# A change to a kernel

A Trainium2 kernel in raw Bass. Each change is traced through the code before it is run; then its result is given, and at the end why.

## The inputs

From the reference program:

~~~python
D_MODEL = 1024
BATCH = 1
SEQ = 512
DEPTH = 2
GRID_W = 64
CTX_LEN = 256
HEAD_DIM = 128
N_Q_HEADS = 4
N_KV_HEADS = 2
ATTN_WIDTH = N_Q_HEADS * HEAD_DIM
KV_WIDTH = N_KV_HEADS * HEAD_DIM
CONV_WIDTH = D_MODEL - ATTN_WIDTH
SHORT_CONV_K = 3
IN_PROJ_WIDTH = ATTN_WIDTH + 2 * KV_WIDTH + 3 * CONV_WIDTH
PROJ_SPLITS = (ATTN_WIDTH,
               ATTN_WIDTH + KV_WIDTH,
               ATTN_WIDTH + 2 * KV_WIDTH,
               ATTN_WIDTH + 2 * KV_WIDTH + CONV_WIDTH,
               ATTN_WIDTH + 2 * KV_WIDTH + 2 * CONV_WIDTH)
Q_BLOCK = 128
ROPE_THETA = 10000.0
POOL_WINDOWS = (2, 4, 8, 16)
N_POOL_GROUPS = len(POOL_WINDOWS)
POOL_GROUP = D_MODEL // N_POOL_GROUPS
D_FF = 2816
FFN_CONV_K = 3
N_MOD = 6
EPS = 1e-6
N_EVEN = (DEPTH + 1) // 2
N_ODD = DEPTH // 2
kernel_name = "hybrid_gqa_shortconv_pool_convglu_dit"
_drawn_inputs = setup_inputs
def setup_inputs(seed: int = 0) -> dict:
    key = jax.random.key(seed)
    ks = jax.random.split(key, 24)
    f32 = jnp.float32
    nrm = lambda k, shape, s: jax.random.normal(k, shape, f32) * s
    d = D_MODEL
    return {
        "x": nrm(ks[0], (BATCH, SEQ, d), 1.0),
        "c": nrm(ks[1], (BATCH, d), 1.0),
        "ctx": nrm(ks[2], (BATCH, CTX_LEN, d), 1.0),
        "c_ctx": nrm(ks[3], (d,), 1.0),
        "ada_w": nrm(ks[4], (DEPTH, d, N_MOD * d), 0.5 * d ** -0.5),
        "ada_b": nrm(ks[5], (DEPTH, N_MOD * d), 0.02),
        "mix_norm": 1.0 + nrm(ks[6], (DEPTH, d), 0.02),
        "ffn_norm": 1.0 + nrm(ks[7], (DEPTH, d), 0.02),
        "even_w_in": nrm(ks[8], (N_EVEN, d, IN_PROJ_WIDTH), d ** -0.5),
        "even_q_gain": 1.0 + nrm(ks[9], (N_EVEN, HEAD_DIM), 0.02),
        "even_k_gain": 1.0 + nrm(ks[10], (N_EVEN, HEAD_DIM), 0.02),
        "even_conv_w": nrm(ks[11], (N_EVEN, SHORT_CONV_K, CONV_WIDTH), SHORT_CONV_K ** -0.5),
        "even_w_out": nrm(ks[12], (N_EVEN, ATTN_WIDTH + CONV_WIDTH, d), (ATTN_WIDTH + CONV_WIDTH) ** -0.5),
        "odd_pool_w": nrm(ks[13], (N_ODD, N_POOL_GROUPS, POOL_GROUP, POOL_GROUP), POOL_GROUP ** -0.5),
        "odd_pool_scale": 1.0 + nrm(ks[14], (N_ODD, d), 0.02),
        "ffn_w_up": nrm(ks[15], (DEPTH, d, 2 * D_FF), d ** -0.5),
        "ffn_conv_w": nrm(ks[16], (DEPTH, FFN_CONV_K, D_FF), FFN_CONV_K ** -0.5),
        "ffn_conv_b": nrm(ks[17], (DEPTH, D_FF), 0.02),
        "ffn_w_down": nrm(ks[18], (DEPTH, D_FF, d), D_FF ** -0.5),
    }
def setup_inputs(seed=0):
    import zlib
    import numpy as np
    out = dict(_drawn_inputs(seed))
    spreads = {}
    factors = {'ctx': 7.528,
     'c_ctx': 2.768,
     'mix_norm': 5.342,
     'ffn_norm': 34.449,
     'even_q_gain': 64.0,
     'even_k_gain': 64.0,
     'odd_pool_scale': 64.0,
     'ffn_conv_b': 50.305}
    for name, (base, spread) in spreads.items():
        noise = np.random.default_rng([zlib.crc32(name.encode()), seed]).standard_normal(out[name].shape)
        drawn = base * np.exp(spread * noise) if base else spread * noise
        out[name] = __import__('jax').numpy.asarray(drawn.astype(out[name].dtype))
    for name, factor in factors.items():
        out[name] = (out[name] * factor).astype(out[name].dtype)
    return out
~~~

## The kernel

This version passes the check below. Parts that the changes do not touch are left out, as marked.

~~~python
import numpy as np
import concourse.bass as bass
from concourse import mybir
from contextlib import ExitStack
from typing import NamedTuple
P = 128
D, SEQ, CTX = 1024, 512, 256
KT = D // P
TT = SEQ // P
HQ, HKV, HD = 4, 2, 128
KEYS = CTX + SEQ
JT = KEYS // P
# ... lines 13 to 22 left out
FFN_SLOTS = FT + 4 * len(PARTS)
FFN_N = [OUT0 + 4, OUT0 + 4 + FFN_SLOTS + 1]
POOL_N = OUT0 + 4 + FFN_SLOTS
# ... lines 26 to 29 left out
C_C, C_CC, C_ADAB, C_MIXN, C_FFNN, C_POOL, C_QG, C_KG, C_ECW = 0, 8, 16, 112, 128, 144, 152, 153, 154
C_ROWS = [128, 38, 88, 88]
SH1, SC1, G1, SH2, SC2, G2 = range(0, 48, 8)
# ... lines 33 to 72 left out
    return s
MIX = mixer_schedule()
T_USE = {u: i for i, u in enumerate(u for u in MIX if u[0] in ("ada", "tr") or u[0] in ("st", "rot") and u[1] >= 5)}
# ... lines 76 to 83 stand in the diff
ADA1 = 12
BY_POOL = (6, 7)
POOL_ORDER = BY_POOL + tuple(range(6))
# ... lines 87 to 95 left out
def slot_at(n0, i=0, u=0):
    g0 = last_gen(n0)
    return Slot(n0 + u + 2 * i, (n0 + u) % 2, (n0 + u) // 2 + i, g0 + u + 2 * i, (g0 + u) % 2, (g0 + u) // 2 + i)
def build(nc, x, c, ctx, c_ctx, ada_w, ada_b, mix_norm, ffn_norm, w_in, q_gain, k_gain, conv_w, w_out,
# ... lines 100 to 102 left out
    with ExitStack() as stack:
        def sb(name, shape, dt=f32):
            return stack.enter_context(nc.sbuf_tensor(name, shape, dt))
        def sem(name):
            return stack.enter_context(nc.semaphore(name))
        xT = sb("xT", [P, KT, SEQ])
# ... lines 109 to 113 left out
        w_raw = sb("w_raw", [P, 2, 2048])
        w_hi, w_lo = sb("w_hi", [P, 2, 2048], f32r), sb("w_lo", [P, 2, 2048], f32r)
        tmp = sb("tmp", [P, 6, SEQ])
# ... lines 117 to 121 left out
        ident, ones = sb("ident", [P, P]), sb("ones", [P, P])
        perm = gp[:, 0, 1:1 + P]
        col = sb("col", [P, 4 * P])
        mod = sb("mod", [P, 2, 48])
        modc = sb("modc", [P, 16])
        gain = sb("gain", [P, 5, KT])
        gainc = sb("gainc", [P, KT])
        silu_c = sb("silu_c", [P, 16])
# ... lines 130 to 135 stand in the diff
        ctxa_lo = h_lo[:, 4:8, :].rearrange("p a (b t) -> p (a b) t", b=2)
        ctx_t = [cb[:, :, :].rearrange("p a (b t) -> p (a b) t", b=2),
# ... lines 138 to 144 stand in the diff
        apads = [ada_flat[:, 0:WP], ada_flat[:, WP:2 * WP], tbl_flat[:, 0:WP], tbl_flat[:, WP:2 * WP]]
        dve_win = [ada_flat[:, 2 * WP:3 * WP], cb[:, :, :].rearrange("p a t -> p (a t)")[:, 0:WP]]
        pool_win = [tbl_flat[:, 2 * WP:3 * WP], acc[:, :, :].rearrange("p a t -> p (a t)")[:, 0:WP]]
        edge_counts = tbl_flat[:, 3 * WP:3 * WP + 16 * len(WINDOWS)].rearrange("p (g a t) -> p g a t", a=2, t=8)
        edge = small[:, :].rearrange("p (a t) -> p a t", t=8)
        pair = [stack.enter_context(nc.psum_tensor(f"pair{i}", [P, 2, SEQ], f32)) for i in range(2)]
        pS = stack.enter_context(nc.psum_tensor("pS", [P, 2, SEQ], f32))
        pT = stack.enter_context(nc.psum_tensor("pT", [P, SEQ], f32))
        pO = stack.enter_context(nc.psum_tensor("pO", [P, SEQ], f32))
        aux = [pS[:, 0, :], pS[:, 1, :], pO[:, :]]
        s_flat = pS[:, :, :].rearrange("p a t -> p (a t)")[:, 0:KEYS]
        const_loaded, rows_loaded, rope_loaded = sem("const_loaded"), sem("rows_loaded"), sem("rope_loaded")
        x_loaded = [sem(f"x_loaded{i}") for i in range(3)]
        w_loaded = [sem(f"w_loaded{i}") for i in range(2)]
        ada_loaded = [sem(f"ada_loaded{i}") for i in range(2)]
        count_loaded = sem("count_loaded")
        rows_zero, set_up = sem("rows_zero"), sem("set_up")
        mm_done = sem("mm_done")
        evac = [sem(f"evac{i}") for i in range(2)]
        ada_mm = sem("ada_mm")
        w_hi_done, w_split = sem("w_hi_done"), sem("w_split")
        w_quarter = sem("w_quarter")
        t_ready, t_read = sem("t_ready"), sem("t_read")
        aux_ready = sem("aux_ready")
        aux_read = [sem(f"aux_read{i}") for i in range(3)]
        prod_done = sem("prod_done")
        acc_done = sem("acc_done")
        ada_ready = sem("ada_ready")
        ada3_loaded, row_copied, ada_cols = sem("ada3_loaded"), sem("row_copied"), sem("ada_cols")
# ... lines 174 to 179 stand in the diff
        win_seq, win_summed = sem("win_seq"), sem("win_summed")
        qsq_ready, qn_ready, q_full, q_half, q_done = (
            sem("qsq_ready"), sem("qn_ready"), sem("q_full"), sem("q_half"), sem("q_done"))
        v_half = sem("v_half")
        s_ready, s_max, s_read, p_ready = sem("s_ready"), sem("s_max"), sem("s_read"), sem("p_ready")
        pt_half, pv_done, o_half, o_read = sem("pt_half"), sem("pv_done"), sem("o_half"), sem("o_read")
        cc_ready, y_half, cv_ready = sem("cc_ready"), sem("y_half"), sem("cv_ready")
        conv_ready, g_ready, hh_ready, h_ready = (
            sem("conv_ready"), sem("g_ready"), sem("hh_ready"), sem("h_ready"))
# ... lines 189 to 197 stand in the diff
        def bank_evacuated(g):
            return evac[g % 2], 2 * (g // 2)
        def pairs(eng, trips, body, unroll=False):
# ... lines 201 to 203 left out
            else:
                with eng.Fori(0, trips) as i:
# ... lines 206 to 210 left out
        def pooled(k):
            return sq[:, k % 2, :] if k in BY_POOL else gp[:, k % 2, 1:1 + SEQ]
        def window_sum(k, engine, places, link):
            src, lo_i, hi_i = apad(k), 0, WP
            for level in range(k // 2 + 1):
# ... lines 216 to 219 left out
                ins = engine.tensor_tensor(dst, src[:, lo_i - left:hi_i - left], src[:, lo_i + right:hi_i + right],
# ... lines 221 to 225 left out
        def q_raw(i):
            return tmp[:, 2 * (i % 3), :] if i < 5 else tbl[:, 2, :] if i == 5 else cb[:, 0, :]
        def q_sq(i):
            return tmp[:, 2 * (i % 3) + 1, :] if i < 5 else tbl[:, 3, :] if i == 5 else cb[:, 1, :]
# ... lines 230 to 237 left out
        def stat_bank(unit):
            return aux[AUX_USE[unit] % 3] if unit in AUX_USE else pT[:, :]
        def stat_ready(unit):
# ... lines 241 to 248 stand in the diff
        block = stack.enter_context(nc.Block())
        @block.sync
        def _(sp):
            sp.dma_start(ident[:], ident_d).then_inc(const_loaded, 16)
            sp.wait_ge(rows_zero, 1)
            stage_rows = acc[:, 0, :].rearrange("p (a b) -> p a b", a=4)
            def rows(t, r, src):
# ... lines 256 to 258 left out
            r = rows(0, 0, c.rearrange("a (k p) -> (a k) p", p=P))
            r = rows(0, r, c_ctx.rearrange("(k p) -> k p", p=P))
            r = rows(0, r, ada_b.rearrange("l (k p) -> (l k) p", p=P))
            rows(0, r, mix_norm.rearrange("l (k p) -> (l k) p", p=P))
            r = rows(1, 0, ffn_norm.rearrange("l (k p) -> (l k) p", p=P))
# ... lines 264 to 296 left out
            for n in range(OUT0 + 4):
                if n < 2:
                    sp.wait_ge(ada_mm, 6 + n)
                else:
                    sp.wait_ge(w_split, n - 1)
# ... lines 302 to 304 left out
            for l in range(2):
                n0 = FFN_N[l]
                up_v = w_up[l].rearrange("(k p) (g j n) -> p k g j n", p=P, g=2, j=FT)
                down_v = w_down[l].rearrange("(j p) (s n) -> p j s n", p=P, n=256)
                for j0, nk in PARTS:
                    def up(i):
                        for u in range(2):
                            s = slot_at(n0, i, u)
                            sp.wait_ge(w_split, s.n - 1)
# ... lines 314 to 318 left out
                    def down(i):
                        for u in range(2):
                            s = slot_at(n0, i, u)
                            sp.wait_ge(w_split, s.n - 1)
# ... lines 323 to 325 left out
                if l == 0:
                    sp.wait_ge(w_split, POOL_N - 1)
# ... lines 328 to 338 left out
        def _(pool):
# ... lines 340 to 344 left out
            def ada_sum(b, src, col_block, next_src, next_block, first=False):
                for q in range(4):
                    w = ada_raw[:, q % 2, :].rearrange("p (k n) -> p k n", k=2)
                    pool.wait_ge(ada_loaded[q % 2], 32 * b + 16 * (q // 2 + 1))
                    nc.gpsimd.tensor_tensor(w, w, silu_c[:, 2 * q:2 * q + 2].unsqueeze(2).to_broadcast([P, 2, SEQ]),
                                            ALU.mult).then_inc(prod_done, 1)
# ... lines 351 to 362 left out
                    if q < 2 or next_src is not None:
                        pool.wait_ge(acc_done, 7 * b + 2 * q + 1)
                        if q < 2:
# ... lines 366 to 374 stand in the diff
            ada_sum(ADA0 - 1, src0, ADA0 + 3, src1, 0)
            with pool.Fori(0, ADA1 - 1) as i:
# ... lines 377 to 380 left out
            def link(ins, last):
                if last:
                    ins.then_inc(win_summed, 1)
                else:
                    steps[0] += 1
                    ins.then_inc(win_seq, 1)
                    pool.wait_ge(win_seq, steps[0])
            for i, k in enumerate(BY_POOL):
                pool.wait_ge(pad_ready, i + 1)
# ... lines 390 to 401 stand in the diff
            def step(s, idx, k, nk, rhs_h, rhs_l, ready=None):
                if idx == 0:
                    pe.wait_ge(w_split, s.n + 1)
                    pe.wait_ge(evac[s.gr], 2 * s.gh)
                if ready is not None:
                    pe.wait_ge(*ready)
                for m in range(2):
                    at = k * 256 + m * P
                    ins = product(pair[s.gr][:, m, :], w_hi[:, s.r, at:at + P], w_lo[:, s.r, at:at + P],
                                  rhs_h, rhs_l, idx == 0, idx == nk - 1)
                if idx == nk - 1:
                    ins.then_inc(mm_done, 1)
# ... lines 414 to 416 left out
            for t in range(4):
                ins = nc.tensor.transpose(aux[0][:, t * P:(t + 1) * P], acc[:, 0, t * P:(t + 1) * P], ident[:])
            ins.then_inc(aux_ready, 1)
            def token_tile(i):
                pe.wait_ge(x_loaded[i % 3], 16 * (i // 3 + 1))
                if i >= TT:
                    pe.wait_ge(ctx_scaled, i - TT + 1)
                if i >= 2:
                    pe.wait_ge(*bank_evacuated(i))
                for kt in range(KT):
                    ins = nc.tensor.transpose(pair[i % 2][:, kt // 4, kt % 4 * P:(kt % 4 + 1) * P],
                                              stage[:, i % 3, kt * P:(kt + 1) * P], ident[:])
                ins.then_inc(mm_done, 1)
            def ada_rows(s):
# ... lines 431 to 436 left out
                for kk in range(4):
                    k = 4 * (s % 2) + kk
                    ins = nc.tensor.matmul(ada_row_bank[b % 2][0:2, :], silu_c[:, k:16:8],
                                           ada_slot[s % ADA_RING][:, kk * 512:(kk + 1) * 512],
                                           start=(k == 0), stop=(k == KT - 1))
                ins.then_inc(ada_mm, 1)
# ... lines 443 to 449 stand in the diff
                                              ident[0:2, 0:2])
                ins.then_inc(ada_cols, 1)
            for kind, i in START:
                if kind == "tokens":
                    token_tile(i)
# ... lines 455 to 465 stand in the diff
                    if k >= 6:
                        return
                    if k == 0:
                        pe.wait_ge(w_split, n + 1)
# ... lines 470 to 474 left out
                    for kt in range(KT):
# ... lines 476 to 478 left out
                        ins = product(dst, ah[:, kt, t], al[:, kt, t], w_hi[:, s.r, w], w_lo[:, s.r, w],
                                      kt == 0, kt == KT - 1)
                    if k in (3, 5):
                        ins.then_inc(mm_done, 1)
                elif n == 1:
                    lat = s._replace(g=7, gr=1, gh=3)
                    step(lat, k, k, KT, a_hi[:, k, :], a_lo[:, k, :])
                    if k == KT - 1:
                        pe.wait_ge(ctxa_ready, KT)
                        pe.wait_ge(*bank_evacuated(8))
                        for m in range(2):
                            for kt in range(KT):
                                at = kt * 256 + m * P
                                ins = product(pair[0][:, 0, m * CTX:(m + 1) * CTX], w_hi[:, s.r, at:at + P],
                                              w_lo[:, s.r, at:at + P], ctxa_hi[:, kt, :], ctxa_lo[:, kt, :],
                                              kt == 0, kt == KT - 1)
                        ins.then_inc(mm_done, 1)
# ... lines 496 to 503 left out
            def ada_reduce(b, use):
# ... lines 505 to 509 left out
                for i in range(4):
                    ins = nc.tensor.matmul(pT[:, i:i + 1], acc[:, 0, i * P:(i + 1) * P], ones[:, 0:1],
                                           start=True, stop=True)
                ins.then_inc(ada_ready, 1)
            for unit in MIX:
# ... lines 515 to 519 left out
                elif kind == "st":
# ... lines 521 to 523 left out
                    else:
                        pe.wait_ge(t_read, T_USE[unit])
                        nc.tensor.matmul(pT[:, :], ones[:], q_sq(unit[1]), start=True, stop=True).then_inc(t_ready, 1)
                elif kind == "rot":
                    if unit == ROTS[0]:
                        pe.wait_ge(rope_loaded, 32)
                    pe.wait_ge(qn_ready, ROTS.index(unit) + 1)
                    if unit in AUX_USE:
                        aux_wait(pe, AUX_USE[unit])
# ... lines 533 to 536 left out
                elif kind == "sc":
                    _, h, q = unit
                    su = SC_USE[unit]
# ... lines 540 to 546 stand in the diff
                        pe.wait_ge(q_done, 7)
                    qs = slice(h * SEQ + q * P, h * SEQ + (q + 1) * P)
                    k0 = HQ * SEQ + (h // 2) * KEYS
                    for at, n in ((0, SEQ), (SEQ, KEYS - SEQ)):
                        ks = slice(k0 + at, k0 + at + n)
                        ins = product(s_flat[:, at:at + n], qk_hi[:, qs], qk_lo[:, qs], qk_hi[:, ks], qk_lo[:, ks],
                                      True, True)
                    ins.then_inc(s_ready, 1)
                elif kind == "tr":
# ... lines 556 to 559 left out
                    for q in range(4):
                        ins = nc.tensor.transpose(pT[:, q * P:(q + 1) * P], p_t[:, q, j * P:(j + 1) * P], ident[:])
                    ins.then_inc(t_ready, 1)
                elif kind == "pv":
                    _, h, j = unit
                    pe.wait_ge(t_read, T_USE[("tr", h, j)] + 1)
                    if j == 0 and h:
                        pe.wait_ge(o_read, h)
# ... lines 568 to 575 stand in the diff
                for b in range(TT):
                    ins = nc.tensor.transpose(pT[:, b * P:(b + 1) * P],
                                              final_tiles[:, m % 4, b * P:(b + 1) * P], ident[:])
                ins.then_inc(t_ready, 1)
            for l in range(2):
                n0 = FFN_N[l]
                norm = 1 + 2 * l
                for part, (j0, nk) in enumerate(PARTS):
                    def up(i):
                        for u in range(2):
                            for k in range(KT):
                                step(slot_at(n0, i, u), k, k, KT, a_hi[:, k, :], a_lo[:, k, :],
                                     (a_ready, norm * KT + k + 1) if part == 0 and u == 0 else None)
# ... lines 589 to 591 left out
                    n0 += nk
                    q0 = l * FT + j0
                    last = l == 1 and part == 2
                    def down(i):
                        for u in range(2):
                            for k in range(nk):
                                step(slot_at(n0, i, u), k, k, nk, h_hi[:, k, :], h_lo[:, k, :],
# ... lines 599 to 601 left out
                                if last and k == 3 and 2 * i + u > 0:
                                    for v in range(2):
                                        out_transposes(2 * (2 * i + u - 1) + v)
# ... lines 605 to 612 stand in the diff
                        g = POOL_N + 8 + t
                        pe.wait_ge(*bank_evacuated(g))
                        for kk in range(2):
                            k = 2 * t + kk
                            pe.wait_ge(a_ready, 2 * KT + k + 1)
                            for m in range(2):
                                at = k * 256 + m * P
# ... lines 620 to 627 stand in the diff
        def _(act):
            def hi_of_slot(s):
                act.wait_ge(w_loaded[s.r], 32 * (W_BEFORE[s.r] + s.half + 2))
                act.wait_ge(mm_done, s.g + 1)
                nc.scalar.activation(w_hi[:, s.r, :], w_raw[:, s.r, :], ACT.Copy).then_inc(w_hi_done, 1)
            def hi_of_first(n):
                act.wait_ge(w_loaded[n], 32 * (W_BEFORE[n] + 1))
                nc.scalar.activation(w_hi[:, n, :], w_raw[:, n, :], ACT.Copy).then_inc(w_hi_done, 1)
            def hi_quarter(n, c):
# ... lines 637 to 640 left out
                nc.scalar.activation(w_hi[:, n % 2, part], w_raw[:, n % 2, part], ACT.Copy)\
                    .then_inc(w_hi_done if c == 3 else w_quarter, 1)
            def square(norm, k, final):
                act.wait_ge(*final)
                f = norm * KT + k
                if f >= 2:
                    act.wait_ge(ss_added, f - 1)
                nc.scalar.activation(sq[:, k % 2, :], xT[:, k, :], ACT.Square).then_inc(sq_ready, 1)
# ... lines 649 to 655 stand in the diff
                    act.wait_ge(n_ready, norm * KT + k + 1)
                    nc.scalar.activation(a_hi[:, k, :], nt[:, k % 2, :], ACT.Identity,
                                         bias=shift[:, k:k + 1]).then_inc(a_half, 1)
            act.wait_ge(aux_ready, 1)
            nc.scalar.activation(col[:, :], aux[0], ACT.Copy).then_inc(aux_read[0], 1)
            act.wait_ge(aux_read[0], 1)
# ... lines 662 to 676 left out
            for i in range(2):
                act.wait_ge(x_loaded[(TT + i) % 3], 32)
# ... lines 679 to 734 left out
            for unit in MIX:
# ... lines 736 to 740 left out
                elif kind == "st":
                    act.wait_ge(*stat_ready(unit))
                    nc.scalar.activation(q_sq(unit[1]), stat_bank(unit), ACT.Sqrt, bias=eps[:, 0:1],
                                         scale=1.0 / HD).then_inc(stat_read(unit)[0], 1)
# ... lines 745 to 766 left out
                elif kind == "cvc":
                    s = slot_at(5 + 3 * unit[1])
                    for v in range(2):
# ... lines 770 to 773 left out
                        nc.scalar.activation(cb[:, v, :], gp[:, v, 1:1 + SEQ], ACT.Copy,
                                             scale=col[:, C_ECW + 4 + ct:C_ECW + 5 + ct]).then_inc(cc_ready, 1)
# ... lines 776 to 781 left out
            def pad_row(i):
                k = POOL_ORDER[i]
                act.wait_ge(n_ready, 2 * KT + i + 1)
                if k in range(2, BY_POOL[0]):
                    act.wait_ge(pool_full, k - 1)
                nc.scalar.activation(apad(k)[:, PAD:PAD + SEQ], nt[:, i % 2, :], ACT.Identity,
                                     bias=mod[:, 1, SH1 + k:SH1 + k + 1]).then_inc(pad_ready, 1)
            for l in range(2):
                n0 = FFN_N[l]
                norm = 1 + 2 * l
# ... lines 792 to 796 left out
                for part, (j0, nk) in enumerate(PARTS):
                    q0 = l * FT + j0
                    def up(i):
                        for u in range(2):
# ... lines 801 to 803 left out
                            nc.scalar.activation(cb[:, v, :], pair[s.gr][:, 0, :], ACT.Identity,
                                                 bias=col[:, bass.ds(c_fcb(l) + jj, 1)],
                                                 scale=col[:, bass.ds(c_fcw(l, 1) + jj, 1)])
# ... lines 807 to 816 left out
                    def out_copy(m):
# ... lines 818 to 820 left out
                        nc.scalar.activation(tmp[:, m % 2, :], pT[:, :], ACT.Copy).then_inc(t_read, 1)
# ... lines 822 to 849 left out
        def _(dve):
            steps = [0]
            def chain(ins):
                steps[0] += 1
                ins.then_inc(dve_seq, 1)
                dve.wait_ge(dve_seq, steps[0])
            def lo(dst, full, hi):
                return nc.vector.tensor_tensor(dst, full, hi.bitcast(f32), ALU.subtract)
            def lo_of_slot(n, r):
                dve.wait_ge(w_hi_done, n + 1)
                lo(w_lo[:, r, :], w_raw[:, r, :], w_hi[:, r, :]).then_inc(w_split, 1)
            def lo_quarter(n, c):
                part = slice(c * 512, (c + 1) * 512)
                if c == 3:
                    dve.wait_ge(w_hi_done, n + 1)
                else:
                    dve.wait_ge(w_quarter, 3 * (n - 2) + c + 1)
                ins = lo(w_lo[:, n % 2, part], w_raw[:, n % 2, part], w_hi[:, n % 2, part])
                if c == 3:
                    ins.then_inc(w_split, 1)
            def lo_next(s):
                lo_of_slot(s.n + 2, s.r)
            def residual(dst, s, v, factor, old):
                if v == 0:
                    dve.wait_ge(mm_done, s.g + 1)
                nc.vector.scalar_tensor_tensor(out=dst, in0=pair[s.gr][:, v, :], scalar=factor, in1=old,
                                               op0=ALU.mult, op1=ALU.add).then_inc(evac[s.gr], 1)
            def add_square(norm, k):
                f = norm * KT + k
                dve.wait_ge(sq_ready, f + 1)
                if k == 0:
                    nc.vector.tensor_copy(ss, sq[:, 0, :]).then_inc(ss_added, 1)
                else:
# ... lines 883 to 902 stand in the diff
                    if k < KT:
# ... lines 904 to 910 stand in the diff
                                                     in1=col[:, gain_col:gain_col + 8], op0=ALU.add, op1=ALU.mult))
            def ada_columns(b, dst, bias):
                dve.wait_ge(ada_ready, b + 1)
                nc.vector.tensor_tensor(dst, pT[:, 0:4], bias, ALU.add).then_inc(t_read, 1)
            nc.vector.memset(acc[:, 0, :], 0.0).then_inc(rows_zero, 1)
            nc.vector.memset(ones[:, :], 1.0)
            nc.vector.memset(gp[:, :, :], 0.0)
            nc.vector.memset(eps[:, :], EPS).then_inc(set_up, 1)
# ... lines 919 to 928 left out
            chain(nc.vector.reciprocal(cstat[:, 2:4], cstat[:, 2:4]))
            for i in range(2):
                t = stage[:, (TT + i) % 3, :]
                nc.vector.tensor_scalar(t, t, cstat[:, 2 + i:3 + i], None, ALU.mult).then_inc(ctx_scaled, 1)
            for i in range(2):
                tokens_out(TT + i, ctx_t[1][:, :, i * P:(i + 1) * P])
# ... lines 935 to 937 left out
            lo_of_slot(0, 0)
            dve.wait_ge(ada_cols, 4)
            nc.vector.tensor_tensor(mod[:, 0, 0:16], aux[0][:, 0:32:2], col[:, C_ADAB:C_ADAB + 16], ALU.add)
            nc.vector.tensor_tensor(modc[:, :], aux[0][:, 1:32:2], col[:, C_ADAB:C_ADAB + 16], ALU.add)\
                .then_inc(mods_done, 1)
            dve.wait_ge(mods_done, 1)
# ... lines 944 to 950 stand in the diff
                    nc.vector.tensor_scalar(t, t, gainc[:, k:k + 1], modc[:, k:k + 1], ALU.mult, ALU.add)\
                        .then_inc(ctxa_full, 1)
# ... lines 953 to 956 left out
            def evac_in(n):
                s = slot_at(n)
                if n == 2:
                    for i, (g, b, j, inc) in enumerate(((9, 0, 2, 1), (9, 1, 4, 1), (10, 0, 0, 2))):
# ... lines 961 to 970 left out
                elif n in (6, 9):
                    dve.wait_ge(mm_done, s.g + 1)
                    for v in range(2):
                        nc.vector.tensor_tensor(cb[:, v, :], cb[:, v, :], pair[s.gr][:, v, :], ALU.mult)\
                            .then_inc(evac[s.gr], 1)
                elif n >= OUT0:
                    for v in range(2):
                        m = 2 * (n - OUT0) + v
                        residual(xT[:, m, :], s, v, mod[:, 0, G1 + m:G1 + m + 1], xT[:, m, :])
                    for v in range(2):
                        add_square(1, 2 * (n - OUT0) + v)
            for unit in MIX:
                kind = unit[0]
                if kind == "ada":
                    at = 16 + 4 * unit[1]
                    ada_columns(unit[1], mod[:, 0, at:at + 4], col[:, C_ADAB + at:C_ADAB + at + 4])
                elif kind == "ev":
                    evac_in(unit[1])
                elif kind == "sp":
                    lo_quarter(unit[1], unit[2])
                elif kind == "st":
                    i = unit[1]
                    dve.wait_ge(*stat_read(unit))
                    chain(nc.vector.reciprocal(q_sq(i), q_sq(i)))
                    g = C_KG if i in (2, 3, 4) else C_QG
                    nc.vector.scalar_tensor_tensor(out=q_raw(i), in0=q_raw(i), scalar=col[:, g:g + 1], in1=q_sq(i),
                                                   op0=ALU.mult, op1=ALU.mult)\
                        .then_inc(q_full if i == 2 else qn_ready, 1)
                elif kind == "rot":
                    i = unit[1]
                    dve.wait_ge(*stat_ready(unit))
                    nc.vector.tensor_tensor(q_sq(i), stat_bank(unit), tbl[:, 1, :], ALU.mult)\
                        .then_inc(stat_read(unit)[0], 1)
                    chain(nc.vector.tensor_tensor(q_raw(i), q_raw(i), tbl[:, 0, :], ALU.mult))
# ... lines 1005 to 1043 left out
            def window_mean(k):
                if k in BY_POOL:
                    dve.wait_ge(win_summed, k - BY_POOL[0] + 1)
                else:
                    dve.wait_ge(pad_ready, POOL_ORDER.index(k) + 1)
                    if k >= 2:
                        dve.wait_ge(a_ready, 2 * KT + k - 1)
                    window_sum(k, nc.vector, dve_win, lambda ins, last: chain(ins))
# ... lines 1052 to 1054 left out
                chain(nc.vector.tensor_tensor(edge, edges(row), edge_counts[:, k // 2], ALU.mult))
                chain(nc.vector.scalar_tensor_tensor(out=row, in0=row, scalar=1.0 / WINDOWS[k // 2], in1=ident_row,
                                                     op0=ALU.mult, op1=ALU.subtract))
                nc.vector.tensor_tensor(edges(row), edge, edges(ident_row), ALU.subtract).then_inc(pool_full, 1)
            def pool_scaled(i):
# ... lines 1060 to 1067 stand in the diff
            for l in range(2):
                n0 = FFN_N[l]
# ... lines 1070 to 1076 stand in the diff
                        for u in range(2):
                            s = slot_at(n0, i, u)
                            q, jj, v = q0 + u + 2 * i, j0 + u + 2 * i, (q0 + u) % 2
                            if l == 0 and u == 1:
                                b = j0 // 2 + i
                                ada_columns(ADA0 + b, mod[:, 1, bass.ds(4 * b, 4)],
                                            col[:, bass.ds(C_ADAB + 48 + 4 * b, 4)])
                            dve.wait_ge(*bank_done(s, 0))
                            nc.vector.scalar_tensor_tensor(
                                out=cb[:, v, :], in0=gp[:, v, 0:SEQ], scalar=col[:, bass.ds(c_fcw(l, 0) + jj, 1)],
                                in1=cb[:, v, :], op0=ALU.mult, op1=ALU.add).then_inc(tap_done, 1)
                            dve.wait_ge(tap_done, q + 1)
                            nc.vector.scalar_tensor_tensor(
                                out=cb[:, v, :], in0=gp[:, v, 2:2 + SEQ], scalar=col[:, bass.ds(c_fcw(l, 2) + jj, 1)],
                                in1=cb[:, v, :], op0=ALU.mult, op1=ALU.add).then_inc(conv_ready, 1)
# ... lines 1092 to 1124 left out
                if l == 0:
# ... lines 1126 to 1128 left out
                    gain_of(gain[:, 2, :], SC1, 1, C_MIXN + 8)
                    gain_of(gain[:, 3, :], SC2, 1, C_FFNN + 8)
                    chain(nc.vector.tensor_tensor(gain[:, 4, :], mod[:, 1, G1:G1 + 8], col[:, C_POOL:C_POOL + 8],
                                                  ALU.mult))
# ... lines 1133 to 1136 left out
                    for k in range(KT):
                        window_mean(k)
                        if k + 4 < KT:
                            pool_scaled(k + 4)
# ... lines 1141 to 1147 stand in the diff
                            m = 2 * t + v
                            residual(xT[:, m, :], s, v, gain[:, 4, m:m + 1], xT[:, m, :])
                        for v in range(2):
# ... lines 1151 to 1154 left out
def shape_constants():
    f = np.float32
    ident = np.eye(P, dtype=f)
    perm = ident[np.arange(P) ^ (HD // 4)]
# ... lines 1159 to 1168 left out
    return {"ident": ident, "perm": perm, "rope": rope, "edge_counts": np.ascontiguousarray(np.tile(inv, (P, 1)))}
# ... lines 1170 to 1185 left out
~~~

## The check

Each version is built for the chip and then run in the instruction-level simulator with its race detector on. The run must end, and the outputs must be finite and agree with the reference within bounds. A version can fail by a data race, a semaphore race, a deadlock, NaN or inf, wrong values, a read of memory that it has not written, or a refusal by the build. The simulator fills memory that was never written with NaN and refuses most reads of bytes that still belong to an earlier tile.

## Change 1, to the kernel above

~~~diff
--- before.py
+++ after.py
@@ -76,8 +76,8 @@
 T_FFN0 = len(T_USE)
 T_OUT = T_FFN0 + 12
 T_READY = {u: i for i, u in enumerate(u for u in T_USE if u[0] != "ada")}
-AUX_USE = {u: i + 2 for i, u in enumerate(u for u in MIX if u[0] in ("st", "rot") and u[1] < 5)}
-AUX_NORM = [1, 2 + len(AUX_USE), 3 + len(AUX_USE), 4 + len(AUX_USE)]
+AUX_USE = {u: i + 3 for i, u in enumerate(u for u in MIX if u[0] in ("st", "rot") and u[1] < 5)}
+AUX_NORM = [1] + [3 + len(AUX_USE) + 2 * i for i in range(3)]
 SC_USE = {u: i for i, u in enumerate(u for u in MIX if u[0] == "sc")}
 ROTS = [u for u in MIX if u[0] == "rot"]
 ADA0 = 8
@@ -130,6 +130,7 @@
         eps = sb("eps", [P, 1])
         cstat = sb("cstat", [P, 4])
         small = sb("small", [P, 16])
+        inv4 = small[:, 12:16]
         red = small[:, 8:9]
         sm = small[:, 0:8].rearrange("p (q a) -> p q a", a=2)
         ctxa_hi = h_hi[:, 4:8, :].rearrange("p a (b t) -> p (a b) t", b=2)
@@ -138,7 +139,7 @@
                  tbl[:, 2:4, :].rearrange("p a (b t) -> p (a b) t", b=2)]
         stage = tmp[:, :, :].rearrange("p (a b) t -> p a (b t)", b=2)
         p_t = tmp[:, :, :].rearrange("p a t -> p (a t)").rearrange("p (q k) -> p q k", q=4)
-        ss, rstd, sq, nt = tmp[:, 0, :], tmp[:, 1, :], tmp[:, 2:4, :], tmp[:, 4:6, :]
+        ss, inv_wide, sq, nt = tmp[:, 0, :], tmp[:, 1, :], tmp[:, 2:4, :], tmp[:, 4:6, :]
         ada_flat = ada_raw[:, :, :].rearrange("p a b -> p (a b)")
         WP = SEQ + 2 * PAD
         tbl_flat = tbl[:, :, :].rearrange("p a t -> p (a t)")
@@ -174,6 +175,7 @@
         silu_done, mods_done, gains_done = sem("silu_done"), sem("mods_done"), sem("gains_done")
         ctx_ss, ctx_std, ctx_scaled = sem("ctx_ss"), sem("ctx_std"), sem("ctx_scaled")
         ctxa_full, ctxa_half, ctxa_ready = sem("ctxa_full"), sem("ctxa_half"), sem("ctxa_ready")
+        inv_ready = sem("inv_ready")
         sq_ready, ss_added = sem("sq_ready"), sem("ss_added")
         n_ready, a_half, a_ready = sem("n_ready"), sem("a_half"), sem("a_ready")
         pad_ready, pool_full = sem("pad_ready"), sem("pool_full")
@@ -189,9 +191,14 @@
         dve_seq = sem("dve_seq")
         tap_done = sem("tap_done")
         out_sent = [sem(f"out_sent{i}") for i in range(2)]
+        def aux_read_at(u):
+            rows = [v + 1 for v in AUX_NORM]
+            if u in rows:
+                return n_ready, (rows.index(u) + 1) * KT
+            return aux_read[u % 3], len([v for v in range(u % 3, u + 1, 3) if v not in rows])
         def aux_wait(eng, u):
             if u >= 3:
-                eng.wait_ge(aux_read[u % 3], u // 3)
+                eng.wait_ge(*aux_read_at(u - 3))
         ada_slot = [w_raw[:, 1, :], ada_flat, w_raw[:, 0, :]]
         ada_slot_loaded = [w_loaded[1], ada3_loaded, w_loaded[0]]
         ada_row_bank = [pT, pO]
@@ -241,8 +248,7 @@
             return (aux_ready, AUX_USE[unit] + 1) if unit in AUX_USE else (t_ready, T_READY[unit] + 1)
         def stat_read(unit):
             if unit in AUX_USE:
-                u = AUX_USE[unit]
-                return aux_read[u % 3], u // 3 + 1
+                return aux_read_at(AUX_USE[unit])
             return t_read, T_USE[unit] + 1
         final_tiles = tmp[:, 2:6, :]
         FINAL_N = N_SLOTS - 4
@@ -366,9 +372,14 @@
                             chunk(src, col_block, q + 2)
                         else:
                             chunk(next_src, next_block, q - 2)
+            def lo_by_pool(n):
+                pool.wait_ge(w_hi_done, n + 1)
+                nc.gpsimd.tensor_tensor(w_lo[:, n % 2, :], w_raw[:, n % 2, :], w_hi[:, n % 2, :].bitcast(f32),
+                                        ALU.subtract).then_inc(w_split, 1)
             pool.wait_ge(ada_mm, 8)
             chunk(src0, 4, 0)
             chunk(src0, 4, 1)
+            lo_by_pool(1)
             ada_sum(0, src0, 4, src0, 5, first=True)
             with pool.Fori(0, ADA0 - 2) as i:
                 ada_sum(i + 1, src0, i + 5, src0, i + 6)
@@ -390,12 +401,30 @@
                 if i:
                     pool.wait_ge(win_summed, i)
                 window_sum(k, nc.gpsimd, pool_win, link)
+            lo_by_pool(POOL_N + 1)
+            lo_by_pool(POOL_N + 2)
         @block.tensor
         def _(pe):
             def product(dst, lh, ll, rh, rl, start, stop):
                 nc.tensor.matmul(dst, lh, rh, start=start, stop=False)
                 nc.tensor.matmul(dst, lh, rl, start=False, stop=False)
                 return nc.tensor.matmul(dst, ll, rh, start=False, stop=stop)
+            def norm_stat(norm):
+                u = AUX_NORM[norm]
+                pe.wait_ge(ss_added, (norm + 1) * KT)
+                aux_wait(pe, u)
+                for i in range(TT):
+                    ins = nc.tensor.matmul(aux[u % 3][:, i:i + 1], ss[:, i * P:(i + 1) * P], ones[:, 0:1],
+                                           start=True, stop=True)
+                ins.then_inc(aux_ready, 1)
+            def norm_rows(norm):
+                u = AUX_NORM[norm] + 1
+                pe.wait_ge(inv_ready, norm + 1)
+                aux_wait(pe, u)
+                for i in range(TT):
+                    ins = nc.tensor.transpose(aux[u % 3][:, i * P:(i + 1) * P], inv_wide[:, i * P:(i + 1) * P],
+                                              ident[:])
+                ins.then_inc(aux_ready, 1)
             def stat(u, rhs):
                 aux_wait(pe, u)
                 nc.tensor.matmul(aux[u % 3], ones[:], rhs, start=True, stop=True).then_inc(aux_ready, 1)
@@ -443,7 +472,7 @@
             def ada_row_columns(b):
                 pe.wait_ge(row_copied, b + 1)
                 if b == 0:
-                    pe.wait_ge(aux_read[0], 1)
+                    pe.wait_ge(*aux_read_at(0))
                 for i in range(4):
                     at = 2 * (4 * b + i)
                     ins = nc.tensor.transpose(aux[0][:, at:at + 2], acc[0:2, b % 2, i * P:(i + 1) * P],
@@ -455,11 +484,11 @@
                 else:
                     ada_rows(i)
                     if i == 5:
-                        pe.wait_ge(ss_added, KT)
-                        stat(AUX_NORM[0], ss)
+                        norm_stat(0)
                     if i % 2 and i > 1:
                         ada_row_columns(i // 2 - 1)
             ada_row_columns(3)
+            norm_rows(0)
             def in_mm(n, k):
                 s = slot_at(n)
                 if n == 2:
@@ -540,7 +569,7 @@
                     if su == 0:
                         pe.wait_ge(q_done, 5)
                         for b in range(3):
-                            pe.wait_ge(aux_read[b], len(range(b, AUX_NORM[1], 3)))
+                            pe.wait_ge(*aux_read_at(AUX_NORM[1] - 1 - b))
                     else:
                         pe.wait_ge(s_read, su)
                     if h == 2 and q == 0:
@@ -568,8 +597,8 @@
                     v = slice((h // 2) * HD, (h // 2 + 1) * HD)
                     product(pO[:, :], v_hi[:, j, v], v_lo[:, j, v], h_hi[:, 8 + j % 2, :], h_lo[:, 8 + j % 2, :],
                             j == 0, j == JT - 1).then_inc(pv_done, 1)
-            pe.wait_ge(ss_added, 2 * KT)
-            stat(AUX_NORM[1], ss)
+            norm_stat(1)
+            norm_rows(1)
             def out_transposes(m):
                 pe.wait_ge(*bank_done(slot_at(FINAL_N + m // 2), m % 2))
                 pe.wait_ge(t_read, T_OUT + m)
@@ -605,8 +634,8 @@
                     pairs(pe, 2, down, unroll=part == 2)
                     n0 += 4
                 if l == 0:
-                    pe.wait_ge(ss_added, 3 * KT)
-                    stat(AUX_NORM[2], ss)
+                    norm_stat(2)
+                    norm_rows(2)
                     pe.wait_ge(w_split, POOL_N + 1)
                     r = POOL_N % 2
                     for t in range(4):
@@ -620,8 +649,8 @@
                                 ins = product(pair[g % 2][:, m, :], w_hi[:, r, at:at + P], w_lo[:, r, at:at + P],
                                               a_hi[:, k, :], a_lo[:, k, :], kk == 0, kk == 1)
                         ins.then_inc(mm_done, 1)
-                    pe.wait_ge(ss_added, 4 * KT)
-                    stat(AUX_NORM[3], ss)
+                    norm_stat(3)
+                    norm_rows(3)
             for m in (6, 7):
                 out_transposes(m)
         @block.scalar
@@ -649,7 +678,7 @@
             def norm_std(norm):
                 u = AUX_NORM[norm]
                 act.wait_ge(aux_ready, u + 1)
-                nc.scalar.activation(rstd, aux[u % 3], ACT.Sqrt, bias=eps[:, 0:1], scale=1.0 / D)\
+                nc.scalar.activation(inv4, aux[u % 3][:, 0:TT], ACT.Sqrt, bias=eps[:, 0:1], scale=1.0 / D)\
                     .then_inc(aux_read[u % 3], 1)
             def norm_tiles(norm, shift, ks):
                 for k in ks:
@@ -883,20 +912,26 @@
                     dve.wait_ge(ss_added, f)
                     nc.vector.tensor_tensor(ss, ss, sq[:, k % 2, :], ALU.add).then_inc(ss_added, 1)
             def rms_inverse(norm):
-                u = AUX_NORM[norm]
-                dve.wait_ge(aux_read[u % 3], u // 3 + 1)
-                chain(nc.vector.reciprocal(rstd, rstd))
+                dve.wait_ge(*aux_read_at(AUX_NORM[norm]))
+                chain(nc.vector.reciprocal(inv4, inv4))
+                nc.vector.tensor_copy(inv_wide.rearrange("p (i t) -> p i t", i=TT),
+                                      inv4.unsqueeze(2).to_broadcast([P, TT, P])).then_inc(inv_ready, 1)
+            def norm_scaled(norm, i, k):
+                u = AUX_NORM[norm] + 1
+                if i == 0:
+                    dve.wait_ge(aux_ready, u + 1)
+                nc.vector.scalar_tensor_tensor(out=nt[:, i % 2, :], in0=xT[:, k, :], scalar=gain[:, norm, k:k + 1],
+                                               in1=aux[u % 3], op0=ALU.mult, op1=ALU.mult).then_inc(n_ready, 1)
             def scaled(norm, k):
                 if k >= 2:
                     dve.wait_ge(a_ready, norm * KT + k - 1)
-                nc.vector.scalar_tensor_tensor(out=nt[:, k % 2, :], in0=xT[:, k, :], scalar=gain[:, norm, k:k + 1],
-                                               in1=rstd, op0=ALU.mult, op1=ALU.mult).then_inc(n_ready, 1)
+                norm_scaled(norm, k, k)
             def normed_lo(norm, k, shift):
                 dve.wait_ge(a_half, norm * KT + k + 1)
                 nc.vector.scalar_tensor_tensor(out=a_lo[:, k, :], in0=nt[:, k % 2, :], scalar=shift[:, k:k + 1],
                                                in1=a_hi[:, k, :].bitcast(f32), op0=ALU.add, op1=ALU.subtract)\
                     .then_inc(a_ready, 1)
-            def norm_tiles(norm, shift, between):
+            def norm_tiles(norm, shift, between=None):
                 if norm:
                     rms_inverse(norm)
                 for k in range(KT + 1):
@@ -904,7 +939,7 @@
                         scaled(norm, k)
                     if k:
                         normed_lo(norm, k - 1, shift)
-                    if k == 4:
+                    if k == 4 and between is not None:
                         between()
             def gain_of(dst, scale_at, layer, gain_col):
                 chain(nc.vector.scalar_tensor_tensor(out=dst, in0=mod[:, layer, scale_at:scale_at + 8], scalar=1.0,
@@ -944,7 +979,7 @@
             gain_of(gain[:, 0, :], SC1, 0, C_MIXN)
             chain(nc.vector.scalar_tensor_tensor(out=gainc[:, :], in0=modc[:, 8:16], scalar=1.0,
                                                  in1=col[:, C_MIXN:C_MIXN + 8], op0=ALU.add, op1=ALU.mult))
-            norm_tiles(0, mod[:, 0, SH1:SH1 + 8], lambda: lo_of_slot(1, 1))
+            norm_tiles(0, mod[:, 0, SH1:SH1 + 8])
             for k in range(KT + 1):
                 if k < KT:
                     t = ctx_t[k // 4][:, k % 4, :]
@@ -1060,8 +1095,7 @@
                 k = POOL_ORDER[i]
                 if i >= 2:
                     dve.wait_ge(pad_ready, i - 1)
-                nc.vector.scalar_tensor_tensor(out=nt[:, i % 2, :], in0=xT[:, k, :], scalar=gain[:, 2, k:k + 1],
-                                               in1=rstd, op0=ALU.mult, op1=ALU.mult).then_inc(n_ready, 1)
+                norm_scaled(2, i, k)
             def pooled_lo(k):
                 dve.wait_ge(a_half, 2 * KT + k + 1)
                 lo(a_lo[:, k, :], pooled(k), a_hi[:, k, :]).then_inc(a_ready, 1)
@@ -1070,7 +1104,7 @@
                 norm = 1 + 2 * l
                 if l == 0:
                     gain_of(gain[:, 1, :], SC2, 0, C_FFNN)
-                norm_tiles(norm, mod[:, l, SH2:SH2 + 8], lambda: lo_next(slot_at(n0 - 1)))
+                norm_tiles(norm, mod[:, l, SH2:SH2 + 8], (lambda: lo_next(slot_at(n0 - 1))) if l == 0 else None)
                 for part, (j0, nk) in enumerate(PARTS):
                     q0 = l * FT + j0
                     def up(i):
@@ -1141,7 +1175,6 @@
                         if k:
                             pooled_lo(k - 1)
                     pooled_lo(KT - 1)
-                    lo_next(slot_at(POOL_N - 1))
                     for t in range(4):
                         s = Slot(POOL_N, POOL_N % 2, POOL_N // 2, POOL_N + 8 + t, t % 2, (POOL_N + 8 + t) // 2)
                         for v in range(2):
~~~

### Trace

1. The hunks, in order.
 - `AUX_USE` starts at 3. `AUX_NORM` becomes 1, 3+L, 5+L, 7+L, and each norm also takes the next use for its rows.
 - `inv4 = small[:, 12:16]` is new. `rstd` (tmp[:, 1]) is renamed `inv_wide`.
 - Semaphore `inv_ready` and helper `aux_read_at` are new; `aux_wait` and `stat_read` go through the helper.
 - Pool: `lo_by_pool(1)` before the first `ada_sum`, then `lo_by_pool(POOL_N + 1)` and `(POOL_N + 2)` at its end. All increment `w_split`.
 - PE: `norm_stat` (four one-column matmuls) and `norm_rows` (four transposes of `inv_wide`) replace `stat` for the norms. The score guard and the ada guard are rewritten.
 - ACT: `norm_std` writes `inv4` from four columns.
 - DVE: reciprocal on `inv4`, broadcast copy to `inv_wide`, and `norm_scaled` with in1 in PSUM.
 - DVE: the splits of slots 1, POOL_N+1 and POOL_N+2 are removed.

2. Use numbers. `q_full if i == 2` suggests that unit 2 has no rotation, so five "st" and four "rot" units give L = 9; L follows from hidden MIX lines, so this is a working value. The uses are 3..11, AUX_NORM = [1, 12, 14, 16], rows = [2, 13, 15, 17]. PE adds one `aux_ready` per use: 0, 1, 2, the nine stats, 12, 13, and so on. Norm 0 reads its rows at `aux_ready` 3 and norm 1 its statistic at 13. The counts agree.

3. Bank reuse through `aux_read_at`.
 - Use 3 waits for aux_read[0] >= 1, use 4 for aux_read[1] >= 1, use 5 for `n_ready` >= 8.
 - Use 11 counts 2, 5, 8, 11 less the row use 2, giving 3; use 10 gives 4; use 9 gives 4.
 - Use 12 waits for aux_read[0] >= 4, use 13 for aux_read[1] >= 4, use 14 for aux_read[2] >= 3.
 - Use 15 waits for aux_read[0] >= 5 (0, 3, 6, 9, 12), use 16 for `n_ready` >= 16, use 17 for aux_read[2] >= 4.

 Each matches the actual increments, since row uses are counted in `n_ready` alone and each norm adds eight.

4. Does a row bank still hold something else? Norm 0's rows go to aux[2] = pO, which is also `ada_row_bank[1]`. `norm_rows(0)` follows `ada_row_columns(3)`, whose `pe.wait_ge(row_copied, b + 1)` demands 4, so the last pO row has been copied. Norm 1 uses both pS banks after the scores; `ss_added` >= 16 comes after the output projection, which depends on every probability tile. Use 3 overwrites the ada columns in aux[0], but it needs q data made from `a_lo`, which DVE makes after reading those columns. These close.

5. Arithmetic and legality. `ss[:, i*P:(i+1)*P]` as stationary and `ones[:, 0:1]` as moving give per-token sums on partitions. The four matmuls with start=True in one bank do not damage each other: the Trainium skill's PSUM page says that the flag clears bits, not data, and none accumulates. The broadcast copy makes every column of block i equal `inv4[:, i]`; its transpose gives the inverse row on all partitions. `norm_scaled` has one PSUM tensor input (in1), which the same page allows; `xT` and gain are SBUF. Pool touches only SBUF.

6. `inv4` overlaps `edge`, which covers all 16 columns of `small`. Could the pool layer's edges overwrite it early? `norm_scaled(2, 0, ...)` waits for `aux_ready`, which follows `norm_rows(2)`, which follows `inv_ready` on the copy. Only then do means run. ACT writes `inv4` again after `ss_added` 32, beyond the last edge. `sm` and `red` stop at column 8. `inv_wide` is read by PE before that same `aux_ready`, ahead of any reuse of tmp[:, 1]. Closed.

7. Deadlock at norm 0? `norm_rows(0)` needs `rms_inverse(0)`, whose call stands in left-out lines; DVE's wait for `ada_cols` 4 is served by PE before `norm_rows(0)`. Pool's first split needs `w_hi_done` 2 from ACT, and nothing printed makes ACT depend on Pool there. No cycle shows.

8. `w_split` now has two incrementing engines. PE waits with `pe.wait_ge(w_split, s.n + 1)`, which identifies slots only if increments come in slot order. Slot 0 is split by DVE (`w_hi_done` >= 1) and slot 1 by Pool (`w_hi_done` >= 2). Is Pool's increment after DVE's? The semaphore it waits on is ACT's, not DVE's. ACT's placement of `hi_of_first(1)` is left out; if it sits behind an `n_ready` wait, DVE's split of slot 0 precedes it in queue order. This point stays undecided.

9. At the pool layer, is Pool's first late increment behind DVE's split of POOL_N? Pool has waited for `pad_ready`, which follows `n_ready` values that DVE gives after layer 0. DVE's ordinary `lo_next` for POOL_N lies earlier in its FIFO. So counts up to POOL_N+1 are DVE's, and Pool's next makes POOL_N+2. Closed. Overwriting w_lo is also safe: `hi_of_slot` waits for `mm_done` before `w_hi_done`.

10. The hand-back to DVE. Pool splits slot POOL_N+2 and should bring the count to POOL_N+3; the next split, of POOL_N+3, is DVE's through `lo_next(s)`, its call in left-out lines of the FFN loop. What holds that one behind Pool's?
 - DVE waits for `w_hi_done` >= POOL_N+4.
 - ACT's `hi_of_slot` for it waits for `w_loaded` of that half and `mm_done` of slot POOL_N+1.
 - SP loads POOL_N+3 after `w_split` >= s.n-1 = POOL_N+2, met by Pool's split of POOL_N+1.
 - PE runs POOL_N+1 after `w_split` >= POOL_N+2, the same increment.

 Nothing in this chain requires Pool's second split to have finished. ACT being past `w_hi_done` POOL_N+3 only permits it to start.

11. Consequence. PE's wait for slot POOL_N+2 is `w_split` >= POOL_N+3. Pool's increment for POOL_N+2 meets it, and so can DVE's for POOL_N+3 if Pool is late. SP's wait before loading POOL_N+4 into the w_raw half Pool reads has the same ambiguity. Before the change every split was on DVE's FIFO, so order was automatic. Timing probably hides it, as norm 3 lies in between, so values would likely be right; the ordering is still missing.

12. Weighing. The aux renumbering, PSUM-sourced scale and `inv4` storage close. The start (step 8) depends on unseen ACT placement. The hand-back at POOL_N+2 / POOL_N+3 has no ordering edge in the printed lines, on any schedule. The data would most likely be correct when run, so the detector's first complaint should be about `w_split`, as a semaphore race. What remains uncertain is whether an unseen line orders the two engines.

Verdict before the run: it fails with a semaphore race (chance of passing: 36 in 100).

### Result

The version failed with a semaphore race.

~~~text
SemaphoreRace: DVE (I-6716) increments semaphore 118:w_split from 51 to 52 and is not ordered after SP (I-7164)'s wait for it >= 51, which can be met by Pool (I-968) (incremented it to 51) and also by this update: on hardware the wait may pass after either.
~~~

## Trying a fix

Steps 10 and 11 found it. The likely POOL_N is 48: SP's wait for 51 precedes loading slot 52, Pool's update to 51 splits slot 50, and DVE's update to 52 splits slot 51. DVE needs a wait for POOL_N + 3 before its first split of that layer.

~~~diff
--- before.py
+++ after.py
@@ -1106,4 +1106,6 @@
                     gain_of(gain[:, 1, :], SC2, 0, C_FFNN)
                 norm_tiles(norm, mod[:, l, SH2:SH2 + 8], (lambda: lo_next(slot_at(n0 - 1))) if l == 0 else None)
+                if l:
+                    dve.wait_ge(w_split, POOL_N + 3)
                 for part, (j0, nk) in enumerate(PARTS):
                     q0 = l * FT + j0
~~~

DVE's update to 52 then follows every increment counted by SP's wait, and by PE's equal wait. Deadlock is unlikely: the earlier version had DVE split this slot inside norm 3, so its high half needs nothing behind the new wait. The hand-over after slot 1 drew no complaint in a run that reached 52. Later faults, in norm 3's last rows or the output, could still be hidden, but none shows in the printed lines. Chance of passing: 88 in 100.

The patched version passed the check.

The run confirms that the added wait removes the fault; the patched version was not run on a chip. It cures the fault: Pool's last split and DVE's next one get a real order. DVE gives up starting layer 1's blocks while Pool still splits; all three splits that Pool took over, of slots 1, `POOL_N + 1` and `POOL_N + 2`, stay there. SP could instead wait before loading `POOL_N + 3`, holding that load back. `POOL_N` as 48 rests on left-out lines, as "likely" says.

## Why change 1 failed

The rule is the detector's: an increment that a wait did not count, but that could also meet it, must be ordered after that wait or after the increments that it counted. DVE's update to 52 was ordered after neither, and SP and PE read the count as a slot number. In the kernel before the change all splits stood on DVE's FIFO. The Trainium skill's overview calls the engines independent; with Pool late, PE would use an unfinished `w_lo` half and SP could overwrite `w_raw` under Pool, so the values on a chip could be wrong (not run).

The trace in hindsight. Steps 10 and 11 decided it and hold: step 10 walked back from DVE's split and reached only Pool's first late split, and step 11 named the very wait reported.

Step 9's statement that the counts up to POOL_N+1 are DVE's overlooks Pool's split of slot 1; the ordering it concludes for POOL_N and POOL_N+1 does not rest on that.

Step 8 left the hand-over from slot 0 to slot 1 open because ACT's order is left out, and the hand-back from slot 1 to slot 2 was not traced. The patched version passed with no wait added at either, so the check found enough order there; the printed lines alone do not show which waits give it. Step 2's L = 9 was a working value from hidden lines, and step 11's remark that timing probably hides the fault is a guess; no run shows either.

To carry over. When increments of one counting semaphore move to a second engine, check each hand-over in both directions: where a wait for the earlier count can also be met by the later increment, the later increment must be ordered after the earlier one, or after every such wait. A wait chain that reaches only one count lower gives neither.
